# A change to a kernel

A Trainium2 kernel in raw Bass. Each change is traced through the code before it is run; then its result is given, and at the end why.

## The inputs

From the reference program:

~~~python
D_MODEL = 1024
BATCH = 1
SEQ = 256
DEPTH = 2
N_MIXERS = 2
N_A_LAYERS = (DEPTH + 1) // 2
N_B_LAYERS = DEPTH // 2
EPS = 1e-6
HG_HEADS = 6
HG_KDIM = 128
HG_VDIM = 128
HG_CHUNK = 64
HG_F = HG_HEADS * HG_KDIM
HG_V = HG_HEADS * HG_VDIM
MLA_HEADS = 6
MLA_Q_LORA = 384
MLA_KV_LORA = 256
MLA_NOPE = 128
MLA_ROPE = 64
MLA_QK = MLA_NOPE + MLA_ROPE
MLA_VDIM = 128
ROPE_THETA = 10000.0
Q_BLOCK = 128
MEM_LEN = 256
MEM_HEADS = 4
MEM_HDIM = 64
MEM_W = MEM_HEADS * MEM_HDIM
MIX_W = 768
OUT_W = MIX_W + MEM_W
HG_IN_W = 2 * HG_F + 2 * HG_V + MEM_W
MLA_IN_W = MLA_Q_LORA + MLA_KV_LORA + MLA_ROPE + MEM_W
D_FF = 2816
CONV_W = 3
DEPTH_2 = 1
CHUNK = 64
D_PLE = 256
D_CONV = 512
CONV_WIDTH = 31
N_HEADS_GLA = 4
D_GLA_K = 256
D_GLA_V = 512
HEAD_K = D_GLA_K // N_HEADS_GLA
HEAD_V = D_GLA_V // N_HEADS_GLA
GATE_RANK = 16
GATE_TAU = 16.0
D_MIX = D_CONV + D_GLA_V
D_IN = 2 * D_CONV + 2 * D_GLA_K + 2 * D_GLA_V + GATE_RANK
_drawn_inputs = setup_inputs
def setup_inputs(seed=0):
    out = dict(first_inputs(seed))
    for name, value in second_inputs(seed + 1).items():
        if name != "x":
            out[name + "_2"] = value
    return out
def setup_inputs(seed=0):
    import zlib
    import numpy as np
    out = dict(_drawn_inputs(seed))
    spreads = {}
    factors = {'mix_norm_g': 3.113,
     'mem_norm_g': 8.0,
     'mem_q_norm_g': 8.0,
     'mem_k_norm_g': 8.0,
     'conv_b': 2.706,
     'hg_out_norm_g': 4.366,
     'mla_qa_norm_g': 8.0,
     'mla_kva_norm_g': 8.0,
     'mla_q_norm_g': 8.0,
     'mla_k_norm_g': 8.0,
     'ffn1_norm_2': 3.646,
     'conv_b_2': 17.719,
     'conv_ln_g_2': 128.215,
     'conv_ln_b_2': 200.0,
     'gate_b_2': 5.132,
     'gla_norm_2': 31.392,
     'ffn2_norm_2': 27.147,
     'ple_norm_2': 200.0,
     'ffn_norm_g': 3.608,
     'mix_norm_2': 3.178,
     'gate_w_up_2': 2.836,
     'p_2': 4.297,
     'ple_w_gate_2': 6.14,
     'ple_w_proj_2': 4.305}
    for name, (base, spread) in spreads.items():
        noise = np.random.default_rng([zlib.crc32(name.encode()), seed]).standard_normal(out[name].shape)
        drawn = base * np.exp(spread * noise) if base else spread * noise
        out[name] = __import__('jax').numpy.asarray(drawn.astype(out[name].dtype))
    for name, factor in factors.items():
        out[name] = (out[name] * factor).astype(out[name].dtype)
    return out
~~~

## The kernel

This version passes the check below. Parts that the changes do not touch are left out, as marked.

~~~python
from contextlib import ExitStack
import numpy as np
import concourse.bass as bass
from concourse import mybir
F32 = mybir.dt.float32
F32R = mybir.dt.float32r
BF16 = mybir.dt.bfloat16
I32 = mybir.dt.int32
U8 = mybir.dt.uint8
ALU = mybir.AluOpType
ACT = mybir.ActivationFunctionType
AX = mybir.AxisListType.X
P = 128
S = 256
T = S // P
D = 1024
KT = D // P
EPS = 1e-6
UNIT = 3072
PIECE = UNIT // 3
NC3 = UNIT // KT
SLOTS = 3
D_FF = 2816
CH = D_FF // P
FFN_UNITS = CH + 1
HEADS = 6
HW = HEADS * P
MEM_HEADS, MEM_HD, MEM_W = 4, 64, 256
# ... lines 29 to 35 stand in the diff
U_F = 0
U_MEM0 = 2
U_Q = 4
U_I = 6
# ... lines 40 to 49 left out
U_IN2 = U_FFN2 + FFN_UNITS
U_OUT2 = U_IN2 + 7
# ... lines 52 to 58 left out
_cols = {}
# ... lines 60 to 68 left out
    _cols[_name] = (_at, _n)
# ... lines 70 to 84 left out
class Count:
    def __init__(self, sem):
        self.sem, self.n, self.turn, self.per = sem, 0, None, 0
# ... lines 88 to 91 left out
    def at(self, n):
# ... lines 93 to 98 left out
def build(nc, stream, vectors, masks, x_in, mem_in, pos_in, ple_in, fin_in, out):
    with ExitStack() as ctx:
        def sb(name, shape, dt=F32):
            return ctx.enter_context(nc.sbuf_tensor(name, shape, dt))
        sems = {}
        def sem(name):
            if name not in sems:
                sems[name] = ctx.enter_context(nc.semaphore(name))
            return sems[name]
        raw = sb("raw", [P, SLOTS, UNIT])
# ... lines 109 to 112 left out
        h_hi, h_lo = h_both[:, :, 0, :], h_both[:, :, 1, :]
# ... lines 114 to 121 left out
        trig = sb("trig", [P, 2, T, HALF])
        small = sb("small", [P, 208])
        mk_flat = sb("mk_sq", [P, T * MEM_W])
        arena = sb("arena", [P, 9984])
        ps = ctx.enter_context(nc.psum_tensor("ps", [P, 8, 512], F32))
        def V(name, i=0, n=1):
            a, w = _cols[name]
            return vec[:, a + i:a + i + n]
        def room(tile, at, shape):
            v = tile[:, at:at + int(np.prod(shape))]
            if len(shape) == 2:
                v = v.rearrange("p (a b) -> p a b", b=shape[1])
            return v
        def A(at, *shape):
            return room(arena, at, shape)
# ... lines 137 to 139 left out
        vflat = mem_v[:, :, :, :].rearrange("p a b c -> p (a b c)")
        ident, causal, tri, ones = V("ident", 0, P), V("causal", 0, P), V("tri", 0, P), V("ones", 0, P)
        xn, junk = A(0, T, D), A(2048, T, D)
        sq_out, rb = A(7168, 4, 512), A(5632, S)
        NORM = small[:, 200:202]
# ... lines 145 to 172 left out
        mp = (A(9088, 3, P), A(9472, 3, P))
        mpT = (room(kflat, 0, (3, P)), room(vflat, 0, (3, P)))
        rope = [room(f, 384 + 64 * i, (T, HALF)) for f in (kflat, vflat) for i in range(2)]
        q_junk = [A(192 * i, QK) for i in range(4)]
        q_junk2 = [room(vflat, 192 * i, (QK,)) for i in range(2)] + [A(9472 + 192 * i, QK) for i in range(2)]
        ksq = [mpT[0][:, 0, :], mpT[0][:, 1, :], mpT[0][:, 2, :], mpT[1][:, 0, :]]
        ga, gs, glu, cy = A(0, 4, S), A(1024, 4, S), A(2048, 4, S + TAPS - 1), A(3192, 4, S)
# ... lines 180 to 186 stand in the diff
        qu, ku = gq, gk
        csq = A(2048, 4, S)
        q7, k7 = A(8056, 2, P), A(8312, 2, P)
        gA = [room(kflat, 512 * i, (4, P)) for i in range(2)]
        gO = [room(vflat, 256 * i, (2, P)) for i in range(2)]
        cum = room(vflat, 512, (2, S))
        go, gosq = A(0, T, 512), A(1024, T * G_HEADS, P)
# ... lines 194 to 198 left out
        rings = [sem(f"raw_loaded{i}") for i in range(SLOTS)]
        s_hi, s_lo, s_used = sem("hi_ready"), sem("lo_ready"), sem("unit_used")
        s_evac, s_chain = sem("unit_evacuated"), sem("dve_chain")
# ... lines 202 to 234 left out
        GATE_ENDS = ((0, 0, 512, 5), (0, 512, 1024, 6), (1, 0, 512, 7), (1, 512, 768, 0), (1, 768, 1024, 1))
# ... lines 236 to 238 left out
        LN = small[:, 144:146]
        YT_BANK = (4, 6, 7)
        HG_UNITS = [U_I, U_I + 1, U_MEM1, U_MEM1 + 1, U_G, U_G + 1]
        Q_BANK, OWN_BANK = {1: 2, 4: 2, 5: 0}, (2, 3, 0)
# ... lines 243 to 249 stand in the diff
        def right(v, m):
            return v.rearrange("p h (b z m) -> p (h b) z m", z=2, m=m)[:, :, 1, :]
        def left(v, m):
            return v.rearrange("p h (b z m) -> p (h b) z m", z=2, m=m)[:, :, 0, :]
        block = ctx.enter_context(nc.Block())
        @block.sync
        def _(sp):
            i0 = _cols["ident"][0]
            def memory_unit(u):
# ... lines 259 to 261 left out
                to = raw[:, u % SLOTS, 0:n].rearrange("p (k n) -> p k n", n=2 * MEM_W)
                a, b = (stream[v + i].rearrange("p (k n) -> p k n", n=NC3) for i in range(2))
                sp.dma_start(to[:, :, 0:NC3], a[:, ks, :]).then_inc(ring, 16)
                sp.dma_start(to[:, :, NC3:2 * MEM_W], b[:, ks, 0:P]).then_inc(ring, 16)
                if u == U_MEM1 + 1:
                    to = raw[:, u % SLOTS, n:UNIT].rearrange("p (k n) -> p k n", n=MEM_W)
                    sp.dma_start(to, b[:, :, P:NC3]).then_inc(ring, 16)
            for t in range(T):
                sp.dma_start(x[:, t, :], x_in[:, t, :]).then_inc(sem(f"x_loaded{t}"), 16)
                if t == 0:
                    sp.dma_start(ident, vectors[:, i0:i0 + P]).then_inc(sem("ident_loaded"), 16)
            sp.dma_start(vec[:, 0:KT], vectors[:, 0:KT]).then_inc(sem("gain_loaded"), 16)
            for p in range(3):
                a = slice(p * PIECE, (p + 1) * PIECE)
                sp.dma_start(raw[:, 0, a], stream[0, :, a]).then_inc(sem(f"first_loaded{p}"), 16)
            for a, b in ((KT, i0), (i0 + P, NV)):
                sp.dma_start(vec[:, a:b], vectors[:, a:b]).then_inc(sem("vec_loaded"), 16)
            sp.dma_start(raw[:, 1, :], stream[1]).then_inc(rings[1], 16)
            sp.dma_start(mem, mem_in).then_inc(sem("mem_loaded"), 16)
            sp.dma_start(small[:, 186:188].bitcast(I32), pos_in).then_inc(sem("pos_loaded"), 16)
            memory_unit(U_MEM0)
            sp.dma_start(msk_f, masks).then_inc(sem("msk_loaded"), 16)
            def turns(a, b):
                with sp.Fori(0, b - a) as i:
                    for s in range(SLOTS):
                        u = a * SLOTS + SLOTS + s
                        sp.wait_ge(s_lo, i * 9 + (3 * (u - SLOTS) + 3))
                        sp.dma_start(raw[:, s, :], stream[bass.ds(i * SLOTS + u, 1)].rearrange("a p n -> p (a n)"))\
                            .then_inc(rings[s], 16)
            def one(u):
                sp.wait_ge(s_lo, (u - SLOTS) * 3 + 3)
# ... lines 293 to 299 stand in the diff
            for a, b in ((U_UQ // SLOTS, U_UKV // SLOTS + 1), (U_OUT2 // SLOTS, (U_OUT2 + 2) // SLOTS + 1)):
                turns(at - 1, a - 1)
                for u in range(a * SLOTS, b * SLOTS):
                    one(u)
                at = b
            turns(at - 1, UNITS // SLOTS - 1)
            for u in range(UNITS // SLOTS * SLOTS, UNITS):
                one(u)
            for t, half in ENDS:
                sp.wait_ge(sem(f"out_done{t}{half}"), 1)
                sp.dma_start(out[t * P:(t + 1) * P, half * 512:half * 512 + 512],
                             xn[:, t, half * 512:half * 512 + 512]).then_inc(sem("out_stored"), 16)
            sp.wait_ge(sem("out_stored"), 16 * 2 * T)
        @block.gpsimd
        def _(pool):
            pool.memset(zero[:, :], 0.0).then_inc(sem("pool_done"), 1)
            pool.wait_ge(sem("memT_lo_done"), 2)
            pool.memset(A(4608, HEADS * S), 0.0).then_inc(sem("pool_done"), 1)
            pool.wait_ge(sem("ident_loaded"), 16)
            pool.wait_ge(sem("vec_loaded"), 16 * 2)
            pool.tensor_copy(mask_b[:, 0, :], ident)
            pool.tensor_copy(mask_b[:, 1, :], causal).then_inc(sem("pool_done"), 1)
            pool.wait_ge(sem("hg_o_ready"), T + 1)
            pool.wait_ge(sem("ma_qT_ready"), 1)
            pool.dma_start(x[:, :, :], x_in).then_inc(sem("x_back"), 16)
            pool.wait_ge(sem("late_factors"), LATE.index(3) + 1)
# ... lines 326 to 331 stand in the diff
        @block.tensor
        def _(pe):
            def pieces(u, end):
                return u * 3 + -(-end // PIECE)
# ... lines 336 to 339 left out
            def full(o, l, r, start=True, stop=True):
                return pe.matmul(o, l, r, start=start, stop=stop, skip_group_check=True)
            def rows(u, c0, n, banks, ah, al, kts=KT, width=NC3, col=0, norm=None, part=None):
                s = u % SLOTS
                for k in range(*(part or (0, kts))):
                    r = slice(k * width + c0, k * width + c0 + n)
                    if k == 0 or pieces(u, r.stop) > pieces(u, r.stop - width):
                        pe.wait_ge(s_lo, pieces(u, r.stop))
                    if norm is not None and k == 2:
                        turn_rest(norm)
                    if norm is not None:
                        pe.wait_ge(sem("hT_ready"), KT * norm + k + 1)
                    for t in range(T):
                        tt = slice(t * P, (t + 1) * P)
                        m = three(ps[:, banks[t], col:col + n], ah[:, k, tt], al[:, k, tt],
                                  w_hi[:, s, r], w_lo[:, s, r], k == 0, k == kts - 1)
                return m
            def mem_rows(l, part, banks):
                u = (U_MEM0, U_MEM1)[l] + part
                for k in ((0, 1, 2, 3, 4, 5), (6, 7))[part]:
                    a = (k - 6 * part) * 2 * MEM_W
                    pe.wait_ge(s_lo, pieces(u, a + 2 * MEM_W))
# ... lines 362 to 366 left out
            def cols(u, j, o, norm=None):
                s = u % SLOTS
                for k in range(KT):
                    r = slice(k * NC3 + j * P, k * NC3 + j * P + P)
                    if k == 0 or pieces(u, r.stop) > pieces(u, r.stop - NC3):
                        pe.wait_ge(s_lo, pieces(u, r.stop))
# ... lines 373 to 387 left out
            def kt_major(u, ah, al, ready, banks=(0, 1, 2, 3), norm=None, units=((0, 1, 2), (3, 4, 5), (6, 7)),
                         midway=None):
                def part(k, e, s, n, start, last):
# ... lines 391 to 394 left out
                for at, ks in enumerate(units):
                    s, whole = (u + at) % SLOTS, ks if at < 2 else ks[:-2]
                    for k in whole:
                        e = (k - min(ks)) * D
                        pe.wait_ge(s_lo, pieces(u + at, e + D))
# ... lines 400 to 404 left out
                    if at < 2:
                        m.then_inc(s_used, 1)
                a, b = ks[-2:]
                for half in range(2):
                    for k in (a, b):
                        e = (k - min(ks)) * D
                        if half == 0:
                            pe.wait_ge(s_lo, pieces(u + 2, e + D))
                            ready(k)
                        for n in (2 * half, 2 * half + 1):
                            m = part(k, e, s, n, False, k == b)
                            if k == b:
                                m.then_inc(s_used if n == 3 else sem("sum_ready"), 1)
# ... lines 418 to 444 left out
            def ffn(i):
# ... lines 446 to 452 left out
                def up_both(j, z):
# ... lines 454 to 460 left out
                    first, last = (low, high) if z else (high, low)
# ... lines 462 to 593 left out
            def ma_output(l):
                pe.wait_ge(sem("ma_pT_done0"), l + 1)
                pe.wait_ge(sem("ma_pT_done1"), l + 1)
                for h in range(MEM_HEADS):
                    par, pair = h % 2, h // 2
# ... lines 599 to 612 left out
            pe.wait_ge(sem("pool_done"), 1)
# ... lines 614 to 713 left out
            for t in range(T):
                pe.wait_ge(sem("pred_done"), 3 + 2 * (LEVELS - 1 + t))
                for h in range(HEADS):
                    o = ps[:, 2 * t + h // 4, (h % 4) * P:(h % 4 + 1) * P]
                    hs = slice(h * P, (h + 1) * P)
# ... lines 719 to 773 left out
            def head_S(h):
# ... lines 775 to 777 left out
                bank = ps[:, h % 2, :]
                if h == 0:
                    pe.wait_ge(sem("pool_done"), 3)
# ... lines 781 to 797 left out
            def head_O(h):
# ... lines 799 to 804 left out
                full(ps[:, 6 + h % 2, P:S], kv[:, 1, vs], pT[:, 2, :], False, True).then_inc(sem("mla_o_ready"), 1)
# ... lines 806 to 808 left out
            rows(U_UQ, 0, 384, (4, 5), y_hi, y_lo, 3, 768).then_inc(sem("uq_ready"), 1)
            pe.wait_ge(sem("cT_done"), 3)
            keys_values(0, (7, 1)).then_inc(sem("ukv_ready"), 1)
            pe.wait_ge(s_evac, EV[U_MLA + 2])
            rows(U_UQ, 384, 384, (6, 0), y_hi, y_lo, 3, 768).then_inc(s_used, 1)
# ... lines 814 to 816 left out
            keys_values(2, (7, 1)).then_inc(s_used, 1)
            head_T(0)
            pe.wait_ge(s_evac, EV[U_UQ])
            pe.wait_ge(sem("k_sums"), 2)
            rows(R_UQ1, 0, 384, (6, 5), y_hi, y_lo, 3, 384).then_inc(s_used, 1)
# ... lines 822 to 824 left out
            pe.wait_ge(s_evac, EV[R_UKV])
# ... lines 826 to 828 left out
            pe.wait_ge(s_evac, EV[R_UQ1])
# ... lines 830 to 860 left out
            for n, u in enumerate(IN2_TILES):
                a, b = TILE_BANKS[n]
                spots = [ps[:, a, 0:S], ps[:, a, S:2 * S], ps[:, b, 0:S]]
                if n == 0:
                    for k in range(KT):
                        pe.wait_ge(s_lo, pieces(u, (k + 1) * NC3))
# ... lines 867 to 878 left out
                m.then_inc(s_used, 1)
                if n == 0:
                    spread(5)
                if n == 1:
                    pe.wait_ge(sem("in2_scaled"), 1)
                    rows(U_IN2 + 2, 0, 256, (4, 5), h_hi, h_lo)
                    cols(U_IN2 + 2, 2, ps[:, 6, 0:S]).then_inc(s_used, 1)
                if n == 2:
                    pe.wait_ge(s_evac, EV[U_IN2 + 2])
# ... lines 888 to 906 stand in the diff
                    for f in range(2):
                        for t in range(T):
                            tt = slice(t * P, (t + 1) * P)
                            m = full(ps[:, bank + par, (2 * f + t) * P:(2 * f + t + 1) * P],
                                     lhs[r, f, tt], rhs[r, f, tt])
# ... lines 912 to 925 stand in the diff
            pe.wait_ge(sem("k7_done"), 1)
            for par in range(2):
                r = slice(par * 64, par * 64 + 64)
# ... lines 929 to 948 stand in the diff
                    for n, pair in enumerate((1, 0)):
                        pe.wait_ge(sem("go_done"), n + 1)
                        for h in (2 * pair, 2 * pair + 1):
                            for t in range(T):
# ... lines 953 to 959 stand in the diff
                        m = full(ps[:, 7, 0:S], ones, cy[:, i, :], i == 0, i == 3)
                    m.then_inc(sem("mean_ready"), 1)
                elif at == 2:
                    pe.wait_ge(sem("ysq_done"), 4)
                    for t in range(T):
                        for i in range(4):
                            m = full(ps[:, 7, S + t:S + t + 1], csq[:, i, t * P:(t + 1) * P], ones[:, 0:1], i == 0, i == 3)
# ... lines 967 to 972 left out
                pe.wait_ge(sem("y_ready"), KT * 2 + at + 1)
# ... lines 974 to 976 left out
            for k in range(2):
                pe.wait_ge(s_lo, pieces(U_PROJ, (k + 1) * D))
# ... lines 979 to 985 left out
            m.then_inc(s_used, 1)
            pe.wait_ge(sem("hT_ready"), KT * 7 + KT)
            def gate_part(k, n):
                t, a, b, bank = GATE_ENDS[n]
# ... lines 990 to 993 left out
            for k in range(KT):
                pe.wait_ge(s_lo, pieces(U_GATE + k // 3, (k % 3) * D + D))
# ... lines 996 to 999 left out
            for n in range(2, 5):
                if n == 4:
                    pe.wait_ge(s_evac, EV[U_PROJ])
# ... lines 1003 to 1006 left out
        def _(act):
            evac = Count(s_evac)
            def copy(o, i, scale=1.0):
                return act.activation(o, i, ACT.Copy, scale=scale)
            def hi(r, u, p, up_done=False):
# ... lines 1012 to 1019 left out
                if u >= SLOTS and (p == 2 or (p == 0 and not up_done)):
                    act.wait_ge(s_used, u - 2 if r is None else r * 3 + (u - 2))
                a = extent(u, p) if r is None else slice(p * PIECE, (p + 1) * PIECE)
                copy(w_hi[:, s, a], raw[:, s, a]).then_inc(s_hi, 1)
            def split(u):
                for p in range(3):
                    hi(None, u, p)
# ... lines 1027 to 1029 left out
            def evac_only(u, *moves):
                act.wait_ge(s_used, u + 1)
# ... lines 1032 to 1034 left out
            def norm_a(i, between=None):
                for b in range(4 if i else 2):
# ... lines 1037 to 1043 left out
                    act.activation(junk[:, t, r], x[:, t, r], ACT.Square, scale=D ** -0.5,
                                   accum_out=small[:, c:c + 1]).then_inc(sem("ss_done"), 1)
                if between:
                    hi(None, between, 2)
            def late_norm(i, gain):
                def square(n):
# ... lines 1050 to 1052 left out
                    act.activation(sq_out[:, n, :], x[:, t, half * 512:half * 512 + 512], ACT.Square, scale=D ** -0.5,
                                   accum_out=small[:, c:c + 1]).then_inc(sem("ss_done"), 1)
                def high(k):
                    act.wait_ge(sem("xT_ready"), 4 * i + k // 2 + 1)
                    copy(h_hi[:, k, :], xt(i, k), V(gain, k)).then_inc(sem("h_hi_done"), 1)
# ... lines 1058 to 1074 left out
            def ffn(i):
                (U0, cw), n0 = FFNS[i], i * CH
                def at(r, n, per=3):
# ... lines 1078 to 1140 left out
            def mem_attention(l):
                for g in range(4):
                    act.wait_ge(sem("ma_mx_done"), 4 * l + g + 1)
                    for pair in range(2):
                        n = 2 * g + pair
                        m = act.activation(ma_p[:, n, :], ps[:, 4 + g, pair * S:(pair + 1) * S], ACT.Exp,
                                           bias=small[:, 96 + n:97 + n], scale=MEM_HD ** -0.5,
                                           accum_out=small[:, 112 + n:113 + n])
# ... lines 1149 to 1219 left out
                        act.wait_ge(sem("pool_done"), 2)
# ... lines 1221 to 1258 left out
            for t in range(T):
                act.wait_ge(sem("hg_o_ready"), t + 1)
                for h in range(HEADS):
# ... lines 1262 to 1264 left out
                    m = act.activation(hsq[:, i - 174, :], ps[:, 2 * t + h // 4, (h % 4) * P:(h % 4 + 1) * P], ACT.Square,
                                       accum_out=small[:, i:i + 1])
# ... lines 1267 to 1357 left out
            act.wait_ge(s_used, R_UKV + 1)
            evac.inc(keys_values(2, (7, 1)))
            act.wait_ge(s_evac, EV[U_UQ])
            head_T(0)
            act.wait_ge(s_evac, EV[R_UKV])
            act.wait_ge(s_used, R_UQ1 + 1)
# ... lines 1364 to 1419 left out
            split(U_IN2 + 5)
            evac_only(U_IN2 + 3, *sigmoids(2, 3))
            act.wait_ge(sem("gl_done"), 1)
            act.activation(g_abs, la, ACT.Abs).then_inc(sem("ga1"), 1)
            act.wait_ge(sem("ga1"), 1)
# ... lines 1425 to 1437 stand in the diff
            act.wait_ge(sem("cum_copied"), 1)
            act.activation(ep, cum, ACT.Exp, scale=1.0 / 16)
            act.activation(en, cum, ACT.Exp, scale=-1.0 / 16).then_inc(sem("gexp_done"), 1)
# ... lines 1441 to 1447 stand in the diff
                low = ps[:, par, :].rearrange("p (a b) -> p a b", b=P)
                copy(gA[par][0:CHUNK, :, :], low[0:CHUNK, :, :])
                m = copy(gA[par][CHUNK:P, :, CHUNK:P], low[CHUNK:P, :, CHUNK:P])
            m.then_inc(sem("gA_low"), 1)
            split(U_IN2 + 8)
            act.wait_ge(sem("g_s_ready"), 4)
# ... lines 1454 to 1479 stand in the diff
                act.activation(csq[:, i, :], cy[:, i, :], ACT.Square).then_inc(sem("ysq_done"), 1)
            for n, i in enumerate(GLA_ORDER[4:]):
                act.wait_ge(sem("yn_done"), n + 1)
                act.activation(csq[:, i, :], cy[:, i, :], ACT.Silu, scale=V("lng", i), bias=V("lnb", i)).then_inc(sem("cs_done"), 1)
# ... lines 1484 to 1502 left out
            def end_sigmoid(n):
                t, a, b, bank = GATE_ENDS[n]
                act.wait_ge(sem("gate_sum"), n + 1)
                act.activation(sg[:, t, a:b], ps[:, bank, 0:b - a], ACT.Sigmoid,
                               scale=NORM[:, t:t + 1]).then_inc(sem("sg_done"), 1)
            def end_square(n):
                t, a, b, _ = GATE_ENDS[n]
                act.wait_ge(sem("x_done"), 4 * 7 + n + 1)
                act.activation(junk[:, t, a:b], x[:, t, a:b], ACT.Square, scale=D ** -0.5,
                               accum_out=small[:, n:n + 1]).then_inc(sem("ss_done"), 1)
# ... lines 1513 to 1527 left out
        def _(dve):
            chain = Count(s_chain)
            def link(ins):
                chain.inc(ins)
                dve.wait_ge(s_chain, chain.at(chain.n))
            def lo(r, u, p):
                if u >= UNITS:
                    return
                n = 3 * u + p + 1
                dve.wait_ge(s_hi, n if r is None else r * 9 + n)
                s = u % SLOTS
                a = extent(u, p) if r is None else slice(p * PIECE, (p + 1) * PIECE)
                dve.tensor_tensor(w_lo[:, s, a], raw[:, s, a], w_hi[:, s, a], ALU.subtract).then_inc(s_lo, 1)
            def split(u):
                for p in range(3):
                    lo(None, u, p)
            def rsqrt(out_, mean, n, t1, t2, scale=1.0, done=None):
# ... lines 1545 to 1555 left out
                if done is not None:
                    m.then_inc(done, 1)
# ... lines 1558 to 1613 left out
            def ffn(i):
                (U0, cw), n0 = FFNS[i], i * CH
                def at(r, n, per=3):
# ... lines 1617 to 1846 left out
            def place(l):
                m = 1 << l
                for half in range(2):
                    n = 2 * l + half
                    bank = n % 4 if l else 6 + half
# ... lines 1852 to 1982 left out
            def k_group(g):
# ... lines 1984 to 1987 left out
                else:
                    dve.wait_ge(s_evac, EV[R_UQ1])
# ... lines 1990 to 2008 left out
            def head_S(h):
                dve.wait_ge(sem("mla_s_ready"), h + 1)
                c, f = 2 * (h % 2), q_factor(0, h) - h % 2
                bank = ps[:, h % 2, :].rearrange("p (a b) -> p a b", b=P)
# ... lines 2013 to 2076 left out
            lo(None, U_FFN2 + 1, 1)
            lo(None, U_FFN2 + 1, 2)
            ffn(2)
            late_norm(5, "mix2", U_FFN2 + CH, 0.5, U_IN2 + 1)
            late_factors(5)
            lo(None, U_IN2 + 1, 1)
# ... lines 2083 to 2089 stand in the diff
                for i, tap in taps[done[0]:done[0] + n]:
                    w, g_ = V("dw", i * TAPS + tap), glu[:, i, tap:tap + S]
                    if tap == TAPS - 1:
                        m = dve.tensor_scalar(cy[:, i, :], g_, w, V("db", i), ALU.mult, ALU.add)
                    else:
                        dve.wait_ge(s_chain, last[i])
                        m = dve.scalar_tensor_tensor(cy[:, i, :], g_, w, cy[:, i, :], ALU.mult, ALU.add)
                    last[i] = chain.inc(m)
                done[0] += n
            def gated(i):
                return dve.tensor_tensor(glu[:, i, pad:pad + S], ga[:, i, :], gs[:, i, :], ALU.mult)
            spots = [(ga, 0), (gs, 0), (ga, 1), (gs, 1), (ga, 2), (gs, 2), (ga, 3), (gs, 3),
                     (gq, 0), (gq, 1), (gk, 0), (gk, 1)]
            def scaled(n):
                dve.wait_ge(s_used, IN2_TILES[n] + 1)
# ... lines 2105 to 2112 left out
            split(U_IN2 + 3)
            dve.wait_ge(s_evac, EV[U_IN2])
            mark = chain.inc(gated(0))
            scaled(1)
            dve.wait_ge(s_chain, chain.at(mark))
# ... lines 2118 to 2125 stand in the diff
                m = dve.scalar_tensor_tensor(la[:, t, :], ps[:, 7, t * 256:(t + 1) * 256], NORM[:, t:t + 1],
                                             V("gb", 0, 256), ALU.mult, ALU.add)
            m.then_inc(sem("gl_done"), 1)
# ... lines 2129 to 2135 stand in the diff
            conv(3)
            scaled(3)
            dve.wait_ge(sem("in2_scaled"), 4)
            conv(7)
            dve.wait_ge(sem("cum_copied"), 1)
            c8, e8 = [v.rearrange("p f (c s) -> p (f c) s", s=CHUNK) for v in (cum, ec)]
            dve.tensor_tensor(e8, c8[:, :, CHUNK - 1:CHUNK].to_broadcast([P, 8, CHUNK]), c8, ALU.subtract).then_inc(sem("ec_in_done"), 1)
# ... lines 2143 to 2150 left out
            link(dve.tensor_tensor(ke, gk, ec, ALU.mult))
            dve.tensor_tensor(ku, gk, ep, ALU.mult).then_inc(sem("gla_in_done"), 1)
            lo(None, U_IN2 + 6, 2)
            for f in range(2):
# ... lines 2155 to 2164 stand in the diff
                for par in range(2):
                    if n:
                        dve.wait_ge(sem("gA_same"), 2)
                    m = dve.copy_predicated(gA[par], msk[:, mask:mask + P].unsqueeze(1).to_broadcast([P, 4, P]),
                                            ps[:, bank + par, :].rearrange("p (a b) -> p a b", b=P))
# ... lines 2170 to 2195 stand in the diff
            split(U_OUT2 + 2)
            dve.wait_ge(sem("var_ready"), 1)
            rsqrt(LN, ps[:, 7, S:S + 2], 2, small[:, 146:148], small[:, 148:150], done=sem("ln_factors"))
            dve.wait_ge(sem("ln_ready"), 1)
            for i in GLA_ORDER[4:]:
                dve.tensor_tensor(cy[:, i, :], cy[:, i, :], ps[:, 5, 0:S], ALU.mult).then_inc(sem("yn_done"), 1)
# ... lines 2202 to 2220 left out
            dve.wait_ge(s_evac, EV[U_PROJ])
            def end_sum(n):
# ... lines 2223 to 2225 left out
                dve.tensor_tensor(x[:, t, r], x[:, t, r], proj[:, t, r], ALU.add).then_inc(sem("x_done"), 1)
# ... lines 2227 to 2254 left out
def lay_out(i):
# ... lines 2256 to 2308 left out
    def conv(layer):
        w, b = i["conv_w"][layer], i["conv_b"][layer]
        g = np.concatenate([w, b[None]], axis=0).reshape(4, 2, CH, P)
        return g.transpose(3, 2, 1, 0).reshape(P, CH * 8)
# ... lines 2313 to 2336 left out
    vectors = np.concatenate([v[n] for n in _cols], axis=1)
# ... lines 2338 to 2366 left out
~~~

## The check

Each version is built for the chip and then run in the instruction-level simulator with its race detector on. The run must end, and the outputs must be finite and agree with the reference within bounds. A version can fail by a data race, a semaphore race, a deadlock, NaN or inf, wrong values, a read of memory that it has not written, or a refusal by the build. The simulator fills memory that was never written with NaN and refuses most reads of bytes that still belong to an earlier tile.

## Change 1, to the kernel above

~~~diff
--- before.py
+++ after.py
@@ -29,7 +29,11 @@
 ROPE, HALF, QK = 64, 32, 192
 G_HEADS, G_K = 4, 64
 TAPS = 31
-SHARED = 10
+LANES, ROUNDS, CARD = 4, TAPS // 4 + 1, 32
+SPAN = 2 * P + 4 * (TAPS // 4)
+EARLY_ROUNDS = 4
+PIECES = LANES * LANES
+SPAN1 = 2 * P + 4 * (EARLY_ROUNDS - 1)
 CHUNK = 64
 WARM = 16
 LEVELS = 8
@@ -180,7 +184,8 @@
         gq, gk, glr = A(4216, 2, S), A(4728, 2, S), A(5240, S)
         gv, gr, la = A(5496, T, 512), A(6520, T, 512), A(7544, T, 256)
         lnr = [A(a, S) for a in (5240, 8568, 8824, 9600)]
-        tapd = A(9088, 7, P)
+        tflat = trig[:, :, :, :].rearrange("p a b c -> p (a b c)")
+        w_tap1, unit_card, w_tap23 = room(tflat, 0, (LANES, 16)), tflat[:, 64:96], A(9736, LANES, 2 * TAPS)
         ple = A(9088, T, 256)
         ep, en, ec, qd = [A(512 * i, 2, S) for i in range(4)]
         kd, ke = A(7544, 2, S), mk_sq
@@ -243,7 +248,14 @@
         IN2_TILES = (U_IN2, U_IN2 + 1, U_IN2 + 3, U_IN2 + 4)
         TILE_BANKS = ((4, 2), (3, 1), (0, 2), (3, 1))
         SPREAD = (1, 3, 4, 5, 6)
-        PE_TAPS = [(3, tap) for tap in range(TAPS)] + [(2, tap) for tap in range(SHARED)]
+        GUEST, HOST = U_OUT2 + 2, U_OUT2 - 1
+        spare = raw[:, GUEST % SLOTS, :]
+        lanes = {1: A(8568, LANES, SPAN1), 2: room(spare, 0, (LANES, SPAN)), 3: room(spare, LANES * SPAN, (LANES, SPAN))}
+        cards = {(1, 0): vflat[:, 0:EARLY_ROUNDS * P], (2, 0): A(8568, ROUNDS * P),
+                 (3, 0): spare[:, 2 * LANES * SPAN:2 * LANES * SPAN + 6 * P], (3, 6): vflat[:, 512:512 + 2 * P]}
+        def card(i, j):
+            j0 = 6 if i == 3 and j >= 6 else 0
+            return cards[(i, j0)][:, (j - j0) * P:(j - j0 + 1) * P]
         PLAIN = [0, 1, 3, 4, 5] + HG_UNITS + [U_MLA, U_MLA + 1, U_MLA + 2, U_UQ, U_UQ + 1, U_UKV] + \
                 [U_IN2, U_IN2 + 1, U_IN2 + 2, U_IN2 + 3, U_IN2 + 5, U_IN2 + 6, U_PROJ]
         EV = {u: i + 1 for i, u in enumerate(PLAIN)}
@@ -293,7 +305,22 @@
                 if u in MEM_UNITS:
                     memory_unit(u)
                     return
+                if u == GUEST:
+                    sp.wait_ge(sem("conv_sums"), 2)
                 sp.dma_start(raw[:, u % SLOTS, :], stream[SWAPPED.get(u, u)]).then_inc(rings[u % SLOTS], 16)
+                if u == GUEST - 2:
+                    shift(1)
+                if u == GUEST - 1:
+                    sp.wait_ge(sem("pool_done"), 7)
+                    shift(2)
+                    shift(3)
+            def shift(i):
+                sp.wait_ge(sem("glu_ready"), i)
+                for s in range(LANES):
+                    n = min(lanes[i].shape[2], S + TAPS - 1 - s)
+                    for g in range(LANES):
+                        sp.dma_start(lanes[i][s * CARD:(s + 1) * CARD, g, 0:n],
+                                     glu[g * CARD:(g + 1) * CARD, i, s:s + n]).then_inc(sem("shift_done"), 16)
             for u in range(SLOTS, U_OUT0):
                 one(u)
             at = U_OUT0 // SLOTS
@@ -326,6 +353,35 @@
             for par in range(2):
                 m = pool.memset(gA[par][CHUNK:P, :, 0:CHUNK], 0.0)
             m.then_inc(sem("pool_done"), 1)
+            d0, i0 = _cols["dw"][0] + TAPS, _cols["ident"][0]
+            for s in range(LANES):
+                rows_ = slice(s * CARD, (s + 1) * CARD)
+                for to, a, n in ((w_tap1, 0, 16), (w_tap23, TAPS, 2 * TAPS)):
+                    pool.dma_start(to[rows_, :, :], vectors[:, d0 + a + s:d0 + a + s + n].rearrange("(g c) n -> c g n", c=CARD))\
+                        .then_inc(sem("taps_loaded"), 16)
+                pool.dma_start(unit_card[rows_, :], vectors[rows_, i0 + s * CARD:i0 + (s + 1) * CARD])\
+                    .then_inc(sem("taps_loaded"), 16)
+            pool.wait_ge(sem("taps_loaded"), 16 * 3 * LANES)
+            def deal(i, j0, n, a):
+                w_all = w_tap1 if i == 1 else w_tap23
+                return pool.tensor_tensor(cards[(i, j0)].rearrange("p (j g m) -> p j g m", g=LANES, m=CARD),
+                                          unit_card.unsqueeze(1).unsqueeze(1).to_broadcast([P, n, LANES, CARD]),
+                                          w_all[:, :, a:a + 4 * (n - 1) + 1:4].rearrange("p g j -> p j g").unsqueeze(3)
+                                          .to_broadcast([P, n, LANES, CARD]), ALU.mult)
+            pool.wait_ge(sem("pool_done"), 4)
+            deal(1, 0, EARLY_ROUNDS, 0).then_inc(sem("pool_done"), 1)
+            pool.wait_ge(sem("pool_done"), 5)
+            pool.memset(w_tap23[(LANES - 1) * CARD:P, :, TAPS - 3:2 * TAPS - 2:TAPS], 0.0).then_inc(sem("pool_done"), 1)
+            pool.wait_ge(sem("pool_done"), 6)
+            pool.wait_ge(s_lo, HOST * 3 + 3)
+            for i in (2, 3):
+                m = pool.memset(lanes[i][:, :, SPAN - 1:SPAN], 0.0)
+            m.then_inc(sem("pool_done"), 1)
+            pool.wait_ge(sem("conv_sums"), 1)
+            deal(2, 0, ROUNDS, 0).then_inc(sem("pool_done"), 1)
+            pool.wait_ge(sem("gla_in_done"), 1)
+            deal(3, 0, 6, TAPS)
+            deal(3, 6, 2, TAPS + 24).then_inc(sem("pool_done"), 1)
             pool.wait_ge(sem("late_factors"), LATE.index(6) + 1)
             pool.dma_start(ple, ple_in).then_inc(sem("ple_loaded"), 16)
             pool.dma_start(fin, fin_in).then_inc(sem("fin_loaded"), 16)
@@ -888,19 +944,19 @@
                     for t in range(T):
                         m = full(ps[:, 7, t * 256:(t + 1) * 256], glr[:, t * P:(t + 1) * P], V("gup", 0, 256))
                     m.then_inc(sem("gate_ready"), 1)
-            def conv(a, b):
-                for n in range(a, b):
-                    i, tap = PE_TAPS[n]
-                    pe.wait_ge(sem("tap_ready"), n + 1)
-                    o = ps[:, 5, (3 - i) * S:(4 - i) * S]
-                    full(o, tapd[:, n % 7, :], glu[:, i, tap:tap + S], tap == 0,
-                         tap == (TAPS if i == 3 else SHARED) - 1).then_inc(sem("tap_used"), 1)
+            def conv(i, a, b):
+                bank, at, end = {1: (4, S, EARLY_ROUNDS), 2: (5, S, ROUNDS), 3: (5, 0, ROUNDS)}[i]
+                for j in range(a, b):
+                    for g in range(LANES):
+                        r = slice(g * CARD, (g + 1) * CARD)
+                        m = full(ps[r, bank, at:at + S], card(i, j)[:, r], lanes[i][:, g, 4 * j:4 * j + S],
+                                 j == 0, j == end - 1)
+                return m
             pe.wait_ge(sem("la_done"), 1)
             for f in range(2):
                 for t in range(T):
                     m = full(ps[:, 6, f * S + t * P:f * S + (t + 1) * P], la[:, t, f * P:(f + 1) * P], tri)
             m.then_inc(sem("cum_ready"), 1)
-            pe.wait_ge(sem("glu3_ready"), 1)
             def pair_scores(bank, lhs, rhs):
                 for par in range(2):
                     r = slice(par * 64, par * 64 + 64)
@@ -912,14 +968,15 @@
                 return m
             pe.wait_ge(sem("in2_scaled"), 3)
             rows(U_IN2 + 5, 0, 384, (0, 2), h_hi, h_lo).then_inc(s_used, 1)
-            conv(0, 3)
+            pe.wait_ge(sem("pool_done"), 5)
+            pe.wait_ge(sem("shift_done"), 16 * PIECES)
+            conv(1, 0, EARLY_ROUNDS).then_inc(sem("conv_sums"), 1)
             pe.wait_ge(s_evac, EV[U_IN2 + 5])
             pe.wait_ge(sem("in2_scaled"), 4)
             pe.wait_ge(sem("gla_in_done"), 1)
             pair_scores(0, kd, qd).then_inc(sem("g_s_ready"), 1)
             pair_scores(6, ku, qu).then_inc(sem("g_s_ready"), 1)
             pair_scores(2, ke, qd).then_inc(sem("g_s_ready"), 1)
-            conv(3, 7)
             pe.wait_ge(sem("gA_low"), 1)
             rows(U_IN2 + 6, 0, 384, (0, 1), h_hi, h_lo, part=(0, 2))
             pe.wait_ge(sem("gA_same"), 2)
@@ -929,20 +986,29 @@
                 for f in range(2):
                     m = full(ps[:, K7_BANK[par], f * P:(f + 1) * P], k7[r, f, :], q7[r, f, :])
             m.then_inc(sem("g_s_ready"), 1)
-            rows(U_IN2 + 6, 0, 384, (0, 1), h_hi, h_lo, part=(2, KT)).then_inc(s_used, 1)
-            conv(7, 13)
-            pe.wait_ge(s_evac, EV[U_IN2 + 6])
+            rows(U_IN2 + 6, 0, 384, (0, 1), h_hi, h_lo, part=(2, 6))
             pe.wait_ge(sem("gA_done"), 1)
             pe.wait_ge(sem("gO_done"), 1)
-            for t in range(T):
-                for h in range(G_HEADS):
-                    par, f = h % 2, h // 2
-                    o, hs = ps[:, 6 + t, h * P:(h + 1) * P], slice(h * P, (h + 1) * P)
-                    if t:
-                        full(o, gO[par][:, f, :], gv[:, 0, hs], True, False)
-                    m = full(o, gA[par][:, 2 * f + t, :], gv[:, t, hs], t == 0, True)
+            def gla_out(heads):
+                for h in heads:
+                    for t in range(T):
+                        par, f = h % 2, h // 2
+                        o, hs = ps[:, 6 + t, h * P:(h + 1) * P], slice(h * P, (h + 1) * P)
+                        if t:
+                            full(o, gO[par][:, f, :], gv[:, 0, hs], True, False)
+                        m = full(o, gA[par][:, 2 * f + t, :], gv[:, t, hs], t == 0, True)
                 m.then_inc(sem("g_o_ready"), 1)
-            conv(13, 26)
+            gla_out((0, 1, 2))
+            rows(U_IN2 + 6, 0, 384, (0, 1), h_hi, h_lo, part=(6, KT)).then_inc(s_used, 1)
+            pe.wait_ge(sem("shift_done"), 16 * PIECES * 3)
+            pe.wait_ge(sem("pool_done"), 8)
+            conv(2, 0, 4)
+            pe.wait_ge(sem("gv_done"), 1)
+            pe.wait_ge(sem("go_squares"), 1)
+            gla_out((3,))
+            conv(2, 4, ROUNDS)
+            pe.wait_ge(sem("pool_done"), 9)
+            conv(3, 0, 6)
             def gla_y(k):
                 at = GLA_ORDER.index(k)
                 if at == 0:
@@ -953,7 +1019,8 @@
                                 m = pe.transpose(ps[:, GT_BANK[pair], (h % 2) * S + t * P:(h % 2) * S + (t + 1) * P],
                                                  go[:, t, h * P:(h + 1) * P], ident)
                         m.then_inc(sem("yT_ready"), 1)
-                    conv(26, len(PE_TAPS))
+                    conv(3, 6, ROUNDS).then_inc(sem("conv_sums"), 1)
+                    pe.wait_ge(s_evac, EV[U_IN2 + 6])
                 elif at == 1:
                     pe.wait_ge(sem("cy_done"), 1)
                     for i in range(4):
@@ -1425,13 +1492,6 @@
             act.activation(g_abs, g_abs, ACT.Exp, scale=-1.0).then_inc(sem("ga2"), 1)
             act.wait_ge(sem("ga2"), 1)
             act.activation(g_abs, g_abs, ACT.Ln, bias=1.0).then_inc(sem("g_ln_done"), 1)
-            def tap_diags(a, b):
-                for n in range(a, b):
-                    i, tap = PE_TAPS[n]
-                    if n >= 7:
-                        act.wait_ge(sem("tap_used"), n - 6)
-                    copy(tapd[:, n % 7, :], ident, V("dw", i * TAPS + tap)).then_inc(sem("tap_ready"), 1)
-            tap_diags(0, 7)
             split(U_IN2 + 6)
             act.wait_ge(sem("cum_ready"), 1)
             copy(cum[:, :, :].rearrange("p a b -> p (a b)"), ps[:, 6, :]).then_inc(sem("cum_copied"), 1)
@@ -1441,7 +1501,6 @@
             act.wait_ge(sem("ec_in_done"), 1)
             act.activation(ec, ec, ACT.Exp, scale=1.0 / 16).then_inc(sem("gexp_done"), 1)
             unit(U_IN2 + 5, *normed(gv, (0, 2), 384))
-            tap_diags(7, 10)
             act.wait_ge(sem("g_s_ready"), 1)
             act.wait_ge(sem("pool_done"), 4)
             for par in range(2):
@@ -1454,26 +1513,28 @@
             for par in range(2):
                 m = copy(gO[par], ps[:, K7_BANK[par], 0:S].rearrange("p (a b) -> p a b", b=P))
             m.then_inc(sem("gO_done"), 1)
-            tap_diags(10, 14)
+            def go_squares(n, heads):
+                act.wait_ge(sem("g_o_ready"), n + 1)
+                for h in heads:
+                    for t in range(T):
+                        i = t * G_HEADS + h
+                        m = act.activation(gosq[:, i, :], ps[:, 6 + t, h * P:(h + 1) * P], ACT.Square,
+                                           accum_out=small[:, 174 + i:175 + i])
+                m.then_inc(sem("go_squares"), 1)
+            go_squares(0, (0, 1, 2))
+            act.wait_ge(s_used, U_IN2 + 6 + 1)
+            for t in range(T):
+                m = copy(gv[:, t, 384:512], ps[:, t, 0:P], NORM[:, t:t + 1])
+            m.then_inc(sem("gv_done"), 1)
+            go_squares(1, (3,))
             evac_only(U_IN2 + 6,
-                      *[lambda t=t: copy(gv[:, t, 384:512], ps[:, t, 0:P], NORM[:, t:t + 1]) for t in range(T)],
                       *[lambda t=t: act.activation(gr[:, t, 0:256], ps[:, t, P:384], ACT.Silu, scale=NORM[:, t:t + 1])
                         for t in range(T)])
-            tap_diags(14, 20)
-            for t in range(T):
-                act.wait_ge(sem("g_o_ready"), t + 1)
-                for h in range(G_HEADS):
-                    i = t * G_HEADS + h
-                    m = act.activation(gosq[:, i, :], ps[:, 6 + t, h * P:(h + 1) * P], ACT.Square,
-                                       accum_out=small[:, 174 + i:175 + i])
-            m.then_inc(sem("go_squares"), 1)
-            tap_diags(20, 33)
             for n, pair in enumerate((1, 0)):
                 act.wait_ge(sem("yT_ready"), 3 + n + 1)
                 for h in (2 * pair, 2 * pair + 1):
                     copy(y_hi[:, 4 + h, :], ps[:, GT_BANK[pair], (h % 2) * S:(h % 2) * S + S], V("glan", h))\
                         .then_inc(sem("y_hi_done"), 1)
-            tap_diags(33, len(PE_TAPS))
             split(U_OUT2 + 2)
             for i in range(4):
                 act.wait_ge(sem("yc_done"), i + 1)
@@ -2083,7 +2144,7 @@
             lo(None, U_IN2 + 1, 2)
             link(dve.memset(glu[:, :, 0:TAPS - 1], 0.0))
             pad = TAPS - 1
-            taps = [(i, tap) for tap in range(TAPS - 1, -1, -1) for i in range(3) if (i, tap) not in PE_TAPS]
+            taps = [(i, tap) for tap in range(TAPS - 1, -1, -1) for i in range(2) if i == 0 or tap >= 4 * EARLY_ROUNDS]
             taps.sort(key=lambda it: it[0] > 0 or it[1] < TAPS - 4)
             done, last = [0], {}
             def conv(n):
@@ -2118,8 +2179,9 @@
             conv(4)
             split(U_IN2 + 4)
             dve.wait_ge(s_evac, EV[U_IN2 + 1])
-            gated(1)
-            link(gated(2))
+            gated(1).then_inc(sem("glu_ready"), 1)
+            gated(2).then_inc(sem("glu_ready"), 1)
+            dve.wait_ge(sem("glu_ready"), 2)
             conv(22)
             dve.wait_ge(sem("gate_ready"), 1)
             for t in range(T):
@@ -2129,7 +2191,7 @@
             scaled(2)
             split(U_IN2 + 5)
             dve.wait_ge(s_evac, EV[U_IN2 + 3])
-            gated(3).then_inc(sem("glu3_ready"), 1)
+            gated(3).then_inc(sem("glu_ready"), 1)
             conv(3)
             dve.wait_ge(sem("g_ln_done"), 1)
             dve.scalar_tensor_tensor(la, la, 0.0, g_abs, ALU.min, ALU.subtract).then_inc(sem("la_done"), 1)
@@ -2155,10 +2217,12 @@
                 dve.tensor_scalar(k7[:, f, 0:CHUNK], ke[:, f, 0:CHUNK], ep[:, f, 127:128], None, ALU.mult)
                 dve.tensor_copy(k7[:, f, CHUNK:P], ke[:, f, CHUNK:P])
                 dve.tensor_copy(q7[:, f, 0:CHUNK], qd[:, f, P:P + CHUNK])
-                m = dve.tensor_scalar(q7[:, f, CHUNK:P], qd[:, f, P + CHUNK:S], ep[:, f, 191:192], None, ALU.mult)
-            m.then_inc(sem("k7_done"), 1)
-            split(U_IN2 + 7)
-            conv(2)
+                dve.tensor_scalar(q7[:, f, CHUNK:P], qd[:, f, P + CHUNK:S], ep[:, f, 191:192], None, ALU.mult)
+            dve.wait_ge(sem("conv_sums"), 1)
+            dve.wait_ge(s_chain, last[1])
+            dve.tensor_tensor(cy[:, 1, :], ps[:, 4, S:2 * S], cy[:, 1, :], ALU.add).then_inc(sem("k7_done"), 1)
+            dve.wait_ge(sem("k7_done"), 1)
+            lo(None, U_IN2 + 7, 0)
             dve.wait_ge(sem("gA_low"), 1)
             for n, (mask, bank) in enumerate(((MU, 6), (MX, 2))):
                 dve.wait_ge(sem("g_s_ready"), n + 2)
@@ -2170,26 +2234,28 @@
                     if n == 0:
                         m.then_inc(sem("gA_same"), 1)
             m.then_inc(sem("gA_done"), 1)
+            lo(None, U_IN2 + 7, 1)
+            lo(None, U_IN2 + 7, 2)
             split(U_IN2 + 8)
-            conv(25)
-            dve.wait_ge(sem("go_squares"), 1)
+            conv(len(taps) - done[0])
+            dve.wait_ge(sem("go_squares"), 2)
             rsqrt(small[:, 72:80], small[:, 174:182], 8, small[:, 24:32], small[:, 48:56], scale=1.0 / P)
             for pair in (1, 0):
+                if pair == 0:
+                    dve.wait_ge(s_evac, EV[U_IN2 + 6])
                 for t in range(T):
                     for h in (2 * pair, 2 * pair + 1):
                         i = 72 + t * G_HEADS + h
                         m = dve.scalar_tensor_tensor(go[:, t, h * P:(h + 1) * P], ps[:, 6 + t, h * P:(h + 1) * P],
                                                      small[:, i:i + 1], gr[:, t, h * P:(h + 1) * P], ALU.mult, ALU.mult)
                 m.then_inc(sem("go_done"), 1)
-            conv(4)
             for n, pair in enumerate((1, 0)):
                 for h in (2 * pair, 2 * pair + 1):
                     y_lo_from(4 + h, GT_BANK[pair], (h % 2) * S, V("glan", h), 12 + 2 * n + 2)
-            conv(len(taps) - done[0])
-            dve.wait_ge(sem("tap_used"), len(PE_TAPS))
+            dve.wait_ge(sem("conv_sums"), 2)
             chain.inc(dve.tensor_scalar(cy[:, 3, :], ps[:, 5, 0:S], V("db", 3), None, ALU.add))
             dve.wait_ge(s_chain, chain.at(chain.n))
-            dve.tensor_tensor(cy[:, 2, :], ps[:, 5, S:2 * S], cy[:, 2, :], ALU.add).then_inc(sem("cy_done"), 1)
+            dve.tensor_scalar(cy[:, 2, :], ps[:, 5, S:2 * S], V("db", 2), None, ALU.add).then_inc(sem("cy_done"), 1)
             dve.wait_ge(sem("mean_ready"), 1)
             for i in range(4):
                 dve.tensor_tensor(cy[:, i, :], cy[:, i, :], ps[:, 7, 0:S], ALU.subtract).then_inc(sem("yc_done"), 1)
~~~

### Trace

1. Hunks in order.
- Constants: LANES 4, ROUNDS 31//4+1 = 8, CARD 32, SPAN 256+28 = 284, SPAN1 256+12 = 268, PIECES 16.
- Buffers: `tapd` goes; `w_tap1` and `unit_card` sit in `trig`, `w_tap23` at arena 9736.
- `lanes` and `cards`: arena 8568, `vflat`, raw slot of GUEST.
- Sync queue: GUEST load waits `conv_sums` 2; `shift(1..3)` issue DMAs on `shift_done`.
- Pool: twelve DMAs on `taps_loaded`, deals and memsets raising `pool_done` to 9.
- PE: new `conv(i, a, b)`, banks 4 and 5; `gla_out` split into heads 0-2 and 3.
- ACT: tap diagonals go; `go_squares` twice, `gv_done` new.
- DVE: taps only for i = 0 and part of 1; `glu_ready` 1..3; `k7_done` moved; `conv_sums` waits; `cy[:, 2]` written from PSUM.

2. Spaces. lanes[1] is 4*268 = 1072, 8568..9640, clear of `w_tap23` at 9736; that one is 248 columns, ending at 9984, the arena's end. Card (2,0) is 1024 columns, 8568..9592, over lanes[1]; `pool.wait_ge(sem("conv_sums"), 1)` stands before `deal(2, 0, ROUNDS, 0)`, so its reader is done. Spare: lanes 2 and 3 take 2272, card (3,0) 768 more, 3040 of 3072. `trig` has 2*2*32 = 128 columns and 96 are used. Whether FFN uses arena 9736 upwards while the tap loads land is in lines left out.

3. Is the tap arithmetic right? lanes[i][s*32+c, g, t] = glu[g*32+c, i, s+t]. Round j reads 4j+t, so the tap is 4j+s. First round j=0 gives taps 0..3; j=3 gives 12..15, meeting DVE's taps 16..30 for i=1; j=7 gives 28..31, where tap 31 does not exist. For s=3 the memset covers columns 28 and 59 (`TAPS - 3:2 * TAPS - 2:TAPS`) on partitions 96..127. Those are exactly j=7 for i=2 (28) and i=3 (31+28). The data column for s=3: n = min(284, 283) = 283, and column 283 is zeroed by `lanes[i][:, :, SPAN - 1:SPAN]`. No NaN times zero arises.

4. Are the new operands legal? The deal writes [P, n, 4, 32]: three free dims per operand, all in SBUF, on Pool. Each matmul has K=128, M=32 and N=256, written to partitions starting at 0, 32, 64 or 96. Each group g owns its own quadrant; `j == 0` starts there, and in bank 5 conv 2 has finished before conv 3 starts. The Trainium skill's PSUM page says a starting matmul clears bits of bank and quadrant, not data, so conv 2's finished sum survives. Legal.

5. `pool_done`: zero 1, arena 2, masks 3, gA 4, deal(1) 5, tap memset 6, lane memset 7, deal(2) 8, deal(3) 9. PE waits 5, 8, 9; sync waits 7. `taps_loaded` is waited at its total, 16*3*4 = 192. Counts agree.

6. Slot reuse. HOST = U_IN2+6 and GUEST = U_IN2+9 share a slot. Pool waits `s_lo, HOST * 3 + 3`, then zeroes the column; shifts 2 and 3 follow `pool_done` 7; the GUEST load waits `conv_sums` 2, raised by the last round of conv 3. Card (3,6) overwrites `cum`; the wait on `gla_in_done` puts that after the exponentials and `ec`. Card (1,0) shares `vflat` with gO, which ACT writes after `g_s_ready` 4, a PE increment later than conv 1. These hold.

7. `shift_done`. Each shift issues 16 DMAs of +16: 256 per shift, 768 in all, on one semaphore. PE waits twice: `16 * PIECES` = 256 before conv 1, and 768 before conv 2. The total at 768 is exact. The 256 wait is partial: can increments of shift(2) help meet it?

8. What precedes shift(2) on the sync queue? `one(GUEST - 1)` with its `s_lo` wait for U_IN2+5, then `pool_done` 7, then `glu_ready` 2. None waits for shift(1) to land.

Does `pool_done` 7 depend on PE having passed the 256 wait? Pool's own waits are `taps_loaded`, `pool_done` 4..6 and `s_lo` for HOST. The last HOST piece on DVE is `lo(None, U_IN2 + 6, 2)`, after the `gla_in_done` increment and before `dve.wait_ge(sem("conv_sums"), 1)`. Before it DVE waits on `in2_scaled` 4 and `cum_copied`, from tiles and cumulative matmuls that PE issues ahead of conv 1. ACT's high parts come from `split(U_IN2 + 6)`, ahead of its `cum_ready` wait, with `s_used` needed only at u-2 = U_IN2+4. No printed wait leads back to conv 1. Lines 2143-2150 are left out, but nothing shown suggests a `conv_sums` wait there.

9. Concretely: PE may sit at `pe.wait_ge(sem("shift_done"), 16 * PIECES)` with 15 DMAs of shift(1) complete, 240. Sync passes `pool_done` 7 and issues shift(2); one of its DMAs completes first and adds 16. The value is 256 and conv 1 reads a lane piece that has not landed. The Trainium skill's DMA page says completion is not FIFO per issuing engine, and warns that two DMAs in flight on one semaphore can let a wait pass early. Sharing one sync queue therefore does not order them. In time, shift(1) has many microseconds of DVE work ahead of shift(2), so the values would likely be right in a run; the ordering itself is missing.

10. Contrast within the code: `x_loaded{t}` and `first_loaded{p}` get a semaphore per DMA, and `vec_loaded` is waited at its full count. A ring's next load waits on `s_lo`, behind the reader. `shift_done` has neither form.

11. Remaining places. DVE taps: 31 + 15 = 46; after sorting, the last i=1 tap is position 30, while the printed conv calls before the `cy[:, 1]` addition total 39 (4+22+3+3+7), so no i=1 tap follows it; `last[1]` is waited. `gla_out((3,))` waits `go_squares` 1 before writing banks 6 and 7 again, and `gv_done` for its columns. DVE waits `go_squares` 2 before `rsqrt`. `tap_ready`, `tap_used` and `glu3_ready` vanish with all their printed waits. The wait on `EV[U_IN2 + 6]` moves behind the transposes; GT_BANK's values are not printed. DVE's addition from bank 4 precedes `k7_done`, which PE awaits before the K7 banks. No deadlock: shift(1) needs only `glu_ready` 1, and DVE reaches that without GUEST-1.

12. Weighing. Layout, counts, slots and banks hold as far as printed. The fault met first is the partial wait on `shift_done`, which increments of shift(2) and shift(3) can meet. The likely report is a semaphore race at conv 1's wait; a detector that takes one queue's DMAs in order would let it pass.

Verdict before the run: it fails with a semaphore race (chance of passing: 30 in 100).

### Result

The version failed with a semaphore race.

~~~text
SemaphoreRace: SP (I-208) increments semaphore 120:shift_done from 256 to 272 and is not ordered after PE (I-5047)'s wait for it >= 256, which can be met by SP (I-188) (incremented it to 16), SP (I-189) (incremented it to 32), SP (I-190) (incremented it to 48), SP (I-191) (incremented it to 64), SP (I-192) (incremented it to 80), SP (I-193) (incremented it to 96), SP (I-194) (incremented it to 112), SP (I-195) (incremented it to 128), SP (I-196) (incremented it to 144), SP (I-197) (incremented it to 160), SP (I-198) (incremented it to 176), SP (I-199) (incremented it to 192), SP (I-200) (incremented it to 208), SP (I-201) (incremented it to 224), SP (I-202) (incremented it to 240), SP (I-203) (incremented it to 256) and also by SP (I-189) (incremented it to 32), SP (I-190) (incremented it to 48), SP (I-191) (incremented it to 64), SP (I-192) (incremented it to 80), SP (I-193) (incremente
~~~

## Trying a fix

Steps 7 to 9 found this. PE's wait for `shift_done` >= 256 counts SP I-188 to I-203, `shift(1)`; SP I-208, which raises 256 to 272, belongs to `shift(2)`, issued without awaiting those sixteen. The message is cut inside its second list of increments.

~~~diff
--- before.py
+++ after.py
@@ -313,4 +313,5 @@
                 if u == GUEST - 1:
                     sp.wait_ge(sem("pool_done"), 7)
+                    sp.wait_ge(sem("shift_done"), 16 * PIECES)
                     shift(2)
                     shift(3)
~~~

All sixteen increments of `shift(1)` now precede every increment of `shift(2)` and `shift(3)`, so neither can help meet 256; 768 remains the full total. The new wait needs only DMAs already issued, so it adds no cycle and no semaphore. Other printed shared counts are waited at full totals, raised in engine order or, for the rings, raised by a next load that waits on `s_lo`, behind the reader. Left-out uses of arena 9736, `trig` and `GT_BANK` could still hide a second fault, but passing is likelier. Chance of passing: 77 in 100.

The patched version passed the check.

The run confirms that `sp.wait_ge(sem("shift_done"), 16 * PIECES)` before `shift(2)` removes the race and that the rest of the change holds in the simulator; the patched version was not run on a chip. The patch cures the fault. It gives up the overlap of `shift(1)` with the later shifts. It adds no order for the sync-queue DMAs behind them: the next one is the load of GUEST, which already waits for `conv_sums` 2, and PE raises that only after its wait for all 768.

## Why change 1 failed

For a wait for at least a count, an increment that the wait did not count is safe when it is ordered after the wait or after the increments that it counted. That rule decides the case. Before the change PE read `glu` in place, behind `glu3_ready` and `tap_ready`, with no DMA between.

The Trainium skill's DMA page says why it matters: completion is not FIFO per issuing engine. On a chip, conv 1 could read lane bytes not yet landed; the delay before `shift(2)` makes this unlikely, and it was not run.

The trace in hindsight. The verdict before the run was right. Steps 7 to 9 decided it, and they hold: the first wait is partial, and nothing on the sync queue before `shift(2)` waited for PE to pass its 256 wait or for `shift(1)` to land. The totals 768 and 192, the 46 DVE taps and the 39 before the `cy[:, 1]` addition also recount. The result settles step 12's doubt whether the detector takes one queue's DMAs in order: for these increments of `shift_done` it does not accept that. Step 8 rested partly on left-out lines 2143-2150, and step 2 left open arena 9736 upwards during FFN; the patched version passes with that placement unchanged, which settles it for the simulator only.

To carry over. When several batches of DMAs raise one semaphore and a consumer waits for the first batch's total, check that the next batch is issued only behind a wait, direct or through other engines, for that same total or for something the consumer does after its wait. A semaphore for each batch removes the question.
